# A change to a kernel

A Trainium2 kernel in raw Bass. Each change is traced through the code before it is run; then its result is given, and at the end why.

## The inputs

From the reference program:

~~~python
D_MODEL = 1024
BATCH = 1
SEQ = 512
DEPTH = 1
EPS = 1e-6
CHUNK = 128
SSD_INNER = D_MODEL
SSD_HEADDIM = 64
SSD_HEADS = SSD_INNER // SSD_HEADDIM
SSD_GROUPS = 2
SSD_STATE = 128
SSD_CONV = 4
SSD_CONV_DIM = SSD_INNER + 2 * SSD_GROUPS * SSD_STATE
LRU_WIDTH = D_MODEL
LRU_BLOCKS = 4
LRU_BLOCK = LRU_WIDTH // LRU_BLOCKS
LRU_CONV = 4
LRU_C = 8.0
RET_HEADS = 4
RET_QK_DIM = D_MODEL // (2 * RET_HEADS)
RET_V_DIM = D_MODEL // RET_HEADS
RET_WIDTH = RET_HEADS * RET_V_DIM
ROPE_BASE = 10000.0
FFN_DIM = 3 * D_MODEL
FFN_CONV = 3
N_BRANCHES = 3
IN_SPLITS = (SSD_INNER, SSD_CONV_DIM, SSD_HEADS, LRU_WIDTH, LRU_WIDTH,
             RET_HEADS * RET_QK_DIM, RET_HEADS * RET_QK_DIM, RET_WIDTH, RET_WIDTH,
             N_BRANCHES * D_MODEL)
IN_PROJ_DIM = sum(IN_SPLITS)
DEPTH_2 = 2
N_A_LAYERS = DEPTH_2 // 2
N_B_LAYERS = DEPTH_2 - N_A_LAYERS
D_FF = 2816
FFN_HALF = 0.5
MEM_TOKENS = 256
MEM_HEADS = 4
MEM_HEAD_DIM = 64
MEM_WIDTH = MEM_HEADS * MEM_HEAD_DIM
def setup_inputs(seed=0):
    out = dict(first_inputs(seed))
    for name, value in second_inputs(seed + 1).items():
        if name != "x":
            out[name + "_2"] = value
    return out
def setup_inputs(seed=0):
    import zlib
    import numpy as np
    out = dict(_drawn_inputs(seed))
    spreads = {}
    factors = {'ssd_conv_b': 2.708,
     'ssd_norm': 3.94,
     'lru_b_a': 8.0,
     'lru_b_i': 8.0,
     'norm_ffn': 2.726,
     'ffn_conv_b': 3.8,
     'mem_norm_g_2': 8.0,
     'g_mem_q_2': 8.0,
     'g_mem_k_2': 8.0,
     'g_q_lora_2': 8.0,
     'g_q_nope_2': 8.0,
     'g_q_rope_2': 8.0,
     'kv_norm_g_2': 8.0,
     'g_ckv_2': 8.0,
     'g_k_nope_2': 8.0,
     'g_k_rope_2': 8.0}
    for name, (base, spread) in spreads.items():
        noise = np.random.default_rng([zlib.crc32(name.encode()), seed]).standard_normal(out[name].shape)
        drawn = base * np.exp(spread * noise) if base else spread * noise
        out[name] = __import__('jax').numpy.asarray(drawn.astype(out[name].dtype))
    for name, factor in factors.items():
        out[name] = (out[name] * factor).astype(out[name].dtype)
    return out
~~~

## The kernel

This version passes the check below. Parts that the changes do not touch are left out, as marked.

~~~python
from contextlib import ExitStack
import numpy as np
import concourse.bass as bass
from concourse import mybir
F32 = mybir.dt.float32
F32R = mybir.dt.float32r
I32 = mybir.dt.int32
ALU = mybir.AluOpType
ACT = mybir.ActivationFunctionType
AX = mybir.AxisListType
P = 128
S = 512
D = 1024
DT = D // P
# ... lines 15 to 22 left out
LRU_BLOCKS, LRU_C = 4, 8.0
RET_HEADS, RET_DK = 4, 128
# ... lines 25 to 34 left out
STAGES = [
    ("lru_x", 8, 8, 0), ("gate1", 8, 8, 0), ("lru", 12, 24, 8), ("xbc", 12, 12, 0), ("dt", 1, 1, 0),
# ... lines 37 to 55 left out
ST, PANELS = schedule()
# ... lines 57 to 89 left out
VECS = [
    ("norm_mix", 8), ("ssd_conv_w", 48), ("ssd_conv_b", 12), ("ssd_dt_bias", 1), ("ssd_a_log", 1), ("ssd_d", 8),
# ... lines 92 to 108 left out
class Attention:
    def __init__(self, sems, heads, chunks, u0, t0, width, scale, pairs, probs, p_tok, scores, turned, outs, lag, stat, cat):
        (self.scored, self.max_ready, self.exp_done, self.prob_ready, self.pt_done, self.pt_copied, self.pv_done,
         self.pv_taken) = sems
        self.heads, self.chunks, self.u0, self.t0, self.width, self.scale = heads, chunks, u0, t0, width, scale
# ... lines 114 to 122 left out
    def columns(self, u, which, e=None):
# ... lines 124 to 140 left out
def build(nc, A, out):
    with ExitStack() as ctx:
        def sb(stack, name, shape, dt=F32):
            return stack.enter_context(nc.sbuf_tensor(name, shape, dt))
        def sem(name):
            return ctx.enter_context(nc.semaphore(name))
# ... lines 147 to 149 left out
        h_hi = sb(ctx, "h_hi", [P, DT, S], F32R)
        h_lo = sb(ctx, "h_lo", [P, DT, S], F32R)
        x = sb(ctx, "x", [P, DT, S])
        stage = sb(ctx, "stage", [P, 2, S])
        tmp = sb(ctx, "tmp", [P, 4, S])
        cpad = sb(ctx, "cpad", [P, 2, S + 4])
        acc = sb(ctx, "acc", [P, S])
        rstd = sb(ctx, "rstd", [P, S])
# ... lines 158 to 161 left out
        small = sb(ctx, "small", [P, 164])
        mat = {name: mats[:, j] for j, name in enumerate(MATS)}
        with ExitStack() as one:
# ... lines 165 to 198 left out
            spare = sb(one, "spare", [P, 2, S])
# ... lines 200 to 239 left out
        x_squares = [tmp[:, k] for k in range(4)] + [stage[:, k] for k in range(2)] + [acc[:], spare[:, 0]]
        by_token = lambda ap: ap.rearrange("p a (b n) -> p (a b) n", n=MEM)
        mem1_hi, mem1_lo = by_token(h_hi[:, 4:8]), by_token(h_lo[:, 4:8])
        mem_k1, mem_v1 = (spare[:, j].rearrange("p (a n) -> p a n", n=MEM) for j in range(2))
        mem_vt1 = rstd[:].rearrange("p (a n) -> p a n", n=MEM)
        cq_hi, cq_lo = h_hi[:, 0:3], h_lo[:, 0:3]
# ... lines 246 to 266 left out
        drained = sem("drained")
# ... lines 268 to 312 left out
        mem_att = [
            Attention(mem_sems, MEM_HEADS, 2, 0, 0, all_keys, MEM_D ** -0.5, True, probs, p_tok, (ps[:, 5], ps[:, 6]),
                      (ps[:, 7],), (ps[:, 4],), 1, 80, lambda t: (cat_hi[:, CONV_T + t], cat_lo[:, CONV_T + t])),
            Attention(mem_sems, MEM_HEADS, 2, MEM_HEADS * CH // 2, MEM_HEADS // 2, all_keys, MEM_D ** -0.5, True, mem_probs,
                      mem_p_tok, (ps[:, 2], ps[:, 3]), (ps[:, 1],), (ps[:, 0],), 1, 80,
                      lambda t: (h_hi[:, MLA_HEADS + t], h_lo[:, MLA_HEADS + t]))]
        mla_att = Attention(attention_sems("mla"), MLA_HEADS, 1, 0, 0, lambda u: P * (u % CH + 1), QK_DIM ** -0.5, False,
                            probs, p_tok, (ps[:, 5], ps[:, 6], ps[:, 2], ps[:, 3]), (ps[:, 7], ps[:, 1]),
                            (ps[:, 0], ps[:, 4]), 2, 144, lambda t: (h_hi[:, t], h_lo[:, t]))
        TAIL = 7
        IDENT, ONES = mat["ident"], mat["ones"]
        eps_col = small[:, 160:161]
# ... lines 325 to 327 left out
        def vcol(name, c, i=None, step=0):
            return col(vec, VCOL[name] + c, i, step)
# ... lines 330 to 386 left out
        def _(pool):
# ... lines 388 to 403 left out
            pool.dma_start(tmp[:], A["ret_decay"]).then_inc(side_loaded, 16)
# ... lines 405 to 426 left out
        def _(pe):
# ... lines 428 to 438 left out
            def bank_free(t, i=None, step=0):
                if t >= BANKS:
                    pe.wait_ge(drained, at(t - BANKS + 1, i, step))
# ... lines 442 to 470 left out
            def norm_sum(ready, value, cols=S, tiles=DT):
# ... lines 472 to 474 left out
                nc.tensor.matmul(ps[:, AUX, 0:cols], ONES, acc[:, 0:cols], start=True, stop=True).then_inc(ss_done, 1)
                norms[0] += 1
                hs[0] += tiles
            def late_sum(two=False):
                late[0] += DT
                norm_sum(tile_squared, late[0], tiles=0)
                if two:
                    nc.tensor.matmul(ps[:, AUX + 1], ONES, spare[:, 0], start=True, stop=True).then_inc(ss_done, 1)
# ... lines 483 to 492 left out
            def sums(*names):
                for name in names:
# ... lines 495 to 498 left out
                    for c in range(n.cols // P):
                        for j in range(n.tiles):
                            mm = nc.tensor.matmul(dst[:, n.heads * c:n.heads * c + n.heads],
                                                  tmp[:, n.slots[j], P * c:P * c + P], ones, start=j == 0, stop=j == n.tiles - 1)
                    mm.then_inc(aux_done, 1)
                    sum_at[name] = aux[0]
            def spread_norms(*names):
                for name in names:
# ... lines 507 to 509 left out
                    for c in range(n.cols // P):
                        for head in range(n.heads):
                            rows = slice(P // n.heads * head, P // n.heads * (head + 1))
                            k = n.stat(c, head)
                            mm = nc.tensor.matmul(dst[rows, P * c:P * c + P],
                                                  small[:, k:k + 1].to_broadcast([P, P // n.heads]), IDENT, start=True, stop=True)
# ... lines 516 to 519 left out
            def memory_sum(value):
                pe.wait_ge(acc_ready, value)
                nc.tensor.matmul(aux_tile()[:, 0:MEM], ONES, acc[:, 0:MEM], start=True, stop=True).then_inc(aux_done, 1)
# ... lines 523 to 532 left out
            def att_start(a, score, tiles):
                pe.wait_ge(aux_used, aux[0])
                pe.wait_ge(rms_done, norms[0])
                pe.wait_ge(drained, tiles)
# ... lines 537 to 569 left out
            gemm("gate1", h_hi, h_lo, (h_ready, h_tile))
            st, conv0 = ST["lru"], 0
            pe.wait_ge(const_loaded, 32)
            for b in range(LRU_BLOCKS):
# ... lines 574 to 582 left out
                for j in range(2):
                    tile_part(n + 1 + j, t + 4 + j, h_hi, h_lo, 0, 1, KB)
            gemm("xbc", h_hi, h_lo)
            tile_part(ST["dt"].n, ST["dt"].t, h_hi, h_lo, 0, 1, KB)
# ... lines 587 to 624 left out
            for hd in range(SSD_HEADS):
# ... lines 626 to 631 left out
                else:
                    tile_part(st.n + p, t + 1, h_hi, h_lo, 0, 1, KB)
# ... lines 634 to 639 left out
            gemm("z", h_hi, h_lo, groups=(0, 1))
            gemm("v", h_hi, h_lo, groups=[0])
            norm_sum(posted, ST["z"].s + 8)
            gemm("v", h_hi, h_lo, groups=[1])
            gemm("br0", br_hi, br_lo, (h_ready, h_tile))
            gemm("qk", h_hi, h_lo)
            for j in range(DT):
                tile_part(ST["g"].n + j, ST["g"].t + j, h_hi, h_lo, 0, 1, KB)
                dst = aux_tile()
                pe.wait_ge(drained, ST["qk"].t + j + 1)
                nc.tensor.matmul(dst, mat["pair_turn"], qk[:, j], start=True, stop=True).then_inc(aux_done, 1)
                dst = aux_tile()
                pe.wait_ge(drained, ST["v"].t + j + 1)
# ... lines 653 to 666 left out
            for hd in range(RET_HEADS):
# ... lines 668 to 679 left out
                for j in range(2):
                    tile_part(st.n + 2 * hd + j, st.t + 4 * hd + 2 + j, h_hi, h_lo, 0, 1, KB)
# ... lines 682 to 685 left out
            gemm("f1_in", h_hi, h_lo, new_x("wo"), after_first=late_sum)
            gemm("f1_out", mid1_hi, mid1_lo, (posted, lambda k: ST["f1_in"].s + k + 1), F1)
            def ffn(name, ready, two=False, h=(h_hi, h_lo), mid=(mid_hi, mid_lo)):
# ... lines 689 to 692 left out
            def memory_turned(drained_to, v_in):
                for j in range(2):
                    pe.wait_ge(drained, drained_to - 1 + j)
# ... lines 696 to 713 left out
            def conv_part(st, j, ready=None):
                tile_part(st.n + j, st.t + j, h_hi, h_lo, 0, 1, KB, ready=ready)
# ... lines 716 to 719 left out
            for j in range(2):
                tile_part(ST["qm0"].n + j, ST["qm0"].t + j, h_hi, h_lo, 0, 1, KB)
# ... lines 722 to 747 left out
            gemm("s1a_in0", h_hi, h_lo, new_x("s0b_out"), after_first=late_sum)
# ... lines 749 to 752 left out
            gemm("s1a_in", h_hi, h_lo)
            gemm("s1a_out", mid_hi, mid_lo, (posted, lambda k: ST["s1a_in0"].s + k + 1), F2)
            st = ST["mla_in"]
            for j in range(5):
                tile_part(st.n + j, st.t + j, h_hi, h_lo, 0, 1, KB, ready=new_x("s1a_out") if j == 0 else None)
# ... lines 758 to 777 left out
            for hd in range(MLA_HEADS):
                t = ST["v_turned"].t + hd
                bank_free(t)
                pe.wait_ge(drained, ST["ukv"].t + 2 * hd + 2)
# ... lines 782 to 810 left out
            pe.wait_ge(drained, ST["wo1"].t)
# ... lines 812 to 834 left out
            gemm("wo1", h_hi, h_lo, (mla_att.pv_taken, lambda k: min(max(k + 1, MLA_HEADS - 1), MLA_HEADS)),
                 more=(mem_att[1].pv_taken, lambda k: mem_att[1].t0 + k - MLA_HEADS + 1 if k >= MLA_HEADS else 0), groups=(0, 1))
            ffn("s1b", new_x("wo1"), h=(h2_hi, h2_lo), mid=(Joined(mid_hi, h_hi), Joined(mid_lo, h_lo)))
        @block.scalar
        def _(act):
# ... lines 840 to 847 left out
                nc.scalar.activation(w_hi[:, n % HL], raw[:, r], ACT.Copy).then_inc(hi_ready, 1)
            def drain(n, t, dst, i=None, step=0, tstep=0, func=ACT.Copy, rows=slice(0, P), cols=S, bias=0.0):
                act.wait_ge(panel_done, at(n + 1, i, step))
                nc.scalar.activation(dst, bank(t)[rows, 0:cols], func, bias=bias).then_inc(drained, 1)
            def stage_slot(s, i=None, step=0):
                if s >= 2:
                    act.wait_ge(posted, at(s - 1, i, step))
                return stage[:, s % 2]
            def gemm(name, dst, func=ACT.Copy, parts=1, groups=None):
                st = ST[name]
                def body(i, o):
                    for b in range(4):
                        for part in range(parts):
                            n = st.n + (4 * o + b) * parts + part
                            split(n + 1, i, 4 * parts)
                        drain(n, st.t + 4 * o + b, dst(4 * o + b, i), i, 4 * parts, 4, func)
                if groups is None:
                    repeat(act, name, 4, body)
                for o in groups or ():
                    body(None, o)
            def to_stage(name):
                return lambda c, i: stage_slot(ST[name].s + c, i, 4)
            def to_pad(name):
                def room(c, i):
                    cv = CV[name] + c
                    if cv >= 2:
                        act.wait_ge(conv_done, at(cv - 1, i, 4))
                    return cpad[:, cv % 2, 4:]
                return room
            def root(dim=D, cols=S, dst=rstd):
                act.wait_ge(ss_done, norms[0] + 1)
                nc.scalar.activation(dst[:, 0:cols], ps[:, AUX, 0:cols], ACT.Sqrt, bias=eps_col, scale=1.0 / dim)\
                    .then_inc(rms_done, 1)
                norms[0] += 1
            def square(name, tile):
                n = NORM[name]
                nc.scalar.activation(tmp[:, n.slots[0], 0:n.cols], tile, ACT.Square).then_inc(act_squared, 1)
            def roots(*names):
                for name in names:
                    n = NORM[name]
                    aux[0] += 1
                    act.wait_ge(aux_done, aux[0])
                    nc.scalar.activation(small[:, n.stats], ps[:, AUX + (aux[0] - 1) % 4, 0:n.stats.stop - n.stats.start],
                                         ACT.Sqrt, bias=eps_col, scale=1.0 / n.dim).then_inc(small_rms, 1)
            def memory_root(r):
                aux[0] += 1
                act.wait_ge(aux_done, aux[0])
                nc.scalar.activation(r[:, 0:MEM], ps[:, AUX + (aux[0] - 1) % 4, 0:MEM], ACT.Sqrt, bias=eps_col,
                                     scale=1.0 / D).then_inc(mem_rms, 1)
            def att_copy(a, u):
                w, hd, q = a.width(u), u // a.per_head, P * a.chunks * (u % a.per_head)
                act.wait_ge(a.pt_done, a.u0 + u + 1)
                src = a.turned[u % len(a.turned)][:, 0:a.chunks * w]
                nc.scalar.activation(a.p_tok[:, hd % 2, 0:w // P, q:q + P * a.chunks],
                                     src.rearrange("p (c n) -> p c n", n=P * a.chunks), ACT.Copy).then_inc(a.pt_copied, 1)
            def att_unit(a, u):
                w, slots = a.width(u), a.probs.shape[1]
                act.wait_ge(a.max_ready, a.u0 + u + 1)
                if u >= slots:
                    act.wait_ge(a.pt_done, a.u0 + u - slots + 1)
                for e in range(a.chunks):
                    ins = nc.scalar.activation(a.prob(u)[:, w * e:w * e + w], a.scores[u % a.ahead][:, w * e:w * e + w],
                                               ACT.Exp, bias=small[:, a.columns(u, 0, e)], scale=a.scale,
                                               accum_out=small[:, a.columns(u, 1, e)])
                ins.then_inc(a.exp_done, 1)
                if u >= a.lag:
                    att_copy(a, u - a.lag)
                if u == a.n - 1:
                    for late in range(a.n - a.lag, a.n):
                        att_copy(a, late)
            split(0)
            for k in range(DT):
                act.wait_ge(x_loaded[k], 16)
                nc.scalar.activation(x_squares[k], x[:, k], ACT.Square).then_inc(act_squared, 1)
            split(1)
            act.wait_ge(consts_ready, 1)
            root()
            split(2)
            nc.scalar.activation(small[0:16, 8:9], vcol("ssd_a_log", 0)[0:16], ACT.Exp).then_inc(sp_exp, 1)
            act.wait_ge(sp_in, 1)
            nc.scalar.activation(small[:, 24:32], small[:, 24:32], ACT.Exp).then_inc(sp_exp, 1)
            for n in range(2, ST["lru_x"].panels):
                split(n + 1)
            gemm("gate1", lambda c, i: pick(sg, c, i, 4), ACT.Sigmoid)
            st = ST["lru"]
            act.wait_ge(lam_ready, 1)
            for b in range(LRU_BLOCKS):
                n, t = st.n + 3 * b, st.t + 6 * b
                split(n + 1)
                for m in range(2):
                    if b:
                        act.wait_ge(posted, st.s + 2 * b - 1 + m)
# ... lines 940 to 946 stand in the diff
                for m in range(2):
                    act.wait_ge(lru_gate, 4 * b + m + 1)
                    nc.scalar.activation(spare[:, m], tmp[:, m], ACT.Sqrt).then_inc(lru_gate, 1)
                for j in range(2):
                    if j:
                        split(n + 3)
                    drain(n + 1 + j, t + 4 + j, stage_slot(st.s + 2 * b + j), func=ACT.Gelu_apprx_tanh)
            st = ST["xbc"]
            pad_of = to_pad("xbc")
            def silu(c, i=None):
                act.wait_ge(conv_done, at(CV["xbc"] + c + 1, i, 4))
                tile = pick(xbc, c, i, 4)
                nc.scalar.activation(tile, tile, ACT.Silu).then_inc(act_done, 1)
            def xbc_body(i, o):
                for b in range(4):
                    c = 4 * o + b
                    split(st.n + c + 1, i, 4)
                    drain(st.n + c, st.t + c, pad_of(c, i), i, 4, 4)
                    if c >= 2:
                        silu(c - 2, i)
            repeat(act, "xbc", 4, xbc_body, peel=True)
            silu(XBC - 2)
            silu(XBC - 1)
            n, t = ST["dt"].n, ST["dt"].t
            split(n + 1)
            drain(n, t, decay[0:16, 0, 0:S], func=ACT.Identity, rows=slice(0, 16), bias=vcol("ssd_dt_bias", 0)[0:16])
            act.wait_ge(sp_in, 2)
            nc.scalar.activation(decay[0:16, 0, S:2 * S], decay[0:16, 0, S:2 * S], ACT.Exp).then_inc(sp_exp, 1)
            gemm("br1", to_stage("br1"))
            st = ST["ssd_y"]
            aux[0] += 6 + DT + 1
            act.wait_ge(aux_used, aux[0])
            def pair_out(p):
                dst = stage_slot(st.s + p)
                act.wait_ge(y_done, 2 * p + 2)
                nc.scalar.activation(dst, bank(st.t + 2 * p), ACT.Copy).then_inc(drained, 1)
                drain(st.n + p, st.t + 2 * p + 1, sg[:, p])
            for hd in range(SSD_HEADS):
                act.wait_ge(bcast_done, hd + 1)
                if hd >= 2:
                    act.wait_ge(y_done, hd - 1)
                for b, cs in BANK_CHUNKS:
                    for c in cs:
                        o = OFF[c] - OFF[cs[0]]
                        ins = nc.scalar.activation(decay[:, hd % 2, OFF[c]:OFF[c] + WIDTH[c]], ps[:, b, o:o + WIDTH[c]],
                                                   ACT.Exp, bias=small[:, 80 + 16 * c + hd:81 + 16 * c + hd])
                    ins.then_inc(decay_done, 1)
                if hd % 2:
                    split(st.n + hd // 2 + 1)
                elif hd:
                    pair_out(hd // 2 - 1)
            pair_out(SSD_HEADS // 2 - 1)
            gemm("z", to_stage("z"), ACT.Silu)
            act.wait_ge(drained, st.t + st.tiles)
            for o in range(2):
                gemm("v", lambda c, i: pick(sgl, c, i, 4), groups=[o])
                half = sg[:, 4 * o:4 * o + 4]
                nc.scalar.activation(half, half, ACT.Sigmoid).then_inc(gate0_ready, 1)
                if o == 0:
                    root()
            gemm("br0", to_stage("br0"))
            gemm("qk", lambda c, i: pick(qk, c, i, 4))
            st = ST["g"]
            for j in range(DT):
                split(st.n + j + 1)
                aux[0] += 2
                act.wait_ge(aux_done, aux[0])
                drain(st.n + j, st.t + j, sgl[:, j], func=ACT.Silu)
            st = ST["ret_y"]
            for hd in range(RET_HEADS):
                split(st.n + 2 * hd + 1)
                for j in range(2):
                    k, t = 2 * hd + j, st.t + 4 * hd + j
                    dst = stage_slot(st.s + k)
                    act.wait_ge(ret_done, k + 1)
                    nc.scalar.activation(dst, bank(t), ACT.Copy).then_inc(drained, 1)
                for j in range(2):
                    k = 2 * hd + j
                    drain(st.n + k, st.t + 4 * hd + 2 + j, qk[:, hd + 4 * j], func=ACT.Sigmoid)
                    if j == 0:
# ... lines 1027 to 1030 left out
            def gates(name, func, ready, first=None):
                st = ST[name]
                early = EARLY.get(name, 0)
                def body(i, o):
                    for pr in range(2):
# ... lines 1036 to 1042 left out
                        nc.scalar.activation(tmp[:, s % 2], tmp[:, s % 2], func).then_inc(act_done, 1)
# ... lines 1044 to 1047 left out
            def silus(name, first=None):
                gates(name, ACT.Silu, lambda c, i: act.wait_ge(drained, at(ST[name].t + 2 * c + 1, i, 4)), first)
# ... lines 1050 to 1052 left out
            def two_roots():
# ... lines 1054 to 1056 left out
                nc.scalar.activation(spare[:, 1], spare[:, 1], ACT.Sqrt, bias=eps_col, scale=1.0 / D).then_inc(rms_done, 1)
                norms[0] += 1
            ffn("s0a", two_roots)
            for n in range(ST["conv0"].n, ST["mem0"].n):
# ... lines 1061 to 1063 left out
                if n == ST["conv1"].n:
                    memory_root(spare[:, 0])
            def memory(l, k, v_in, behind=None):
                st = ST[f"mem{l}"]
                act.wait_ge(drained, st.t)
# ... lines 1069 to 1100 left out
            act.wait_ge(drained, st.t)
            for g in range(3):
# ... lines 1103 to 1109 left out
                if g == 1:
                    memory_root(rstd)
# ... lines 1112 to 1123 left out
            act.wait_ge(drained, st.t - MLA_HEADS)
            squares_of(0)
            for hd in range(MLA_HEADS):
                act.wait_ge(v_turned, hd + 1)
                nc.scalar.activation(v_mla[:, :, P * hd:P * hd + P],
                                     bank(ST["v_turned"].t + hd).rearrange("p (c n) -> p c n", n=P), ACT.Copy)\
                    .then_inc(drained, 1)
            squares_of(1)
            for g in range(5):
# ... lines 1133 to 1140 left out
                if g == 2:
                    act.wait_ge(drained, st.t + 6)
                squares_of(g + 2)
            def behind(j):
                roots_of(5 + j)
                if j < 3:
                    act.wait_ge(drained, ST["mem1"].t + j + 1)
# ... lines 1148 to 1162 left out
        def _(dve):
# ... lines 1164 to 1166 left out
            def done(ins):
                steps.up(ins)
                dve.wait_ge(dve_step, steps.value())
# ... lines 1170 to 1182 left out
            def drained_tile(t, i=None, step=0):
                dve.wait_ge(drained, at(t + 1, i, step))
# ... lines 1185 to 1213 left out
            def square_sum(src, final, cols=S, scratch=None):
                sq = (tmp[:, 3] if scratch is None else scratch)[:, 0:cols]
                done(v.tensor_tensor(sq, src, src, ALU.mult))
                ins = v.tensor_tensor(acc[:, 0:cols], acc[:, 0:cols], sq, ALU.add)
# ... lines 1218 to 1221 left out
            def clear_acc():
                done(v.memset(acc[:], 0.0))
            def reciprocal_root(cols=S, r=rstd):
                dve.wait_ge(rms_done, norms[0] + 1)
                done(v.reciprocal(r[:, 0:cols], r[:, 0:cols]))
                norms[0] += 1
            def scaled(n, t, dst, i=None, step=0, scale=rstd[:]):
                dve.wait_ge(panel_done, at(n + 1, i, step))
                v.tensor_tensor(dst, bank(t), scale, ALU.mult).then_inc(drained, 1)
# ... lines 1231 to 1234 left out
            def normalise(src, gain, hi, lo, tiles=range(DT), cols=S, r=rstd):
                for k in tiles:
                    h = tmp[:, 2 + k % 2, 0:cols]
                    done(v.scalar_tensor_tensor(out=h, in0=src[:, k], scalar=gain(k), in1=r[:, 0:cols],
                                                op0=ALU.mult, op1=ALU.mult))
                    halves(hi[:, k], lo[:, k], h, h_ready)
            def convolve(dst, src, taps, weight, bias, c, i, step, final, first):
# ... lines 1242 to 1244 left out
                else:
                    done(v.tensor_scalar(dst, src[:, first:first + S], w[0], bias(c, i, step), ALU.mult, ALU.add))
                for k in range(1, taps):
                    ins = v.scalar_tensor_tensor(out=dst, in0=src[:, first + k:first + k + S], scalar=w[k], in1=dst,
                                                 op0=ALU.mult, op1=ALU.add)
# ... lines 1250 to 1253 left out
            def log1p_twice(n, z, w):
                done(v.tensor_scalar(z, n, 2.0, None, ALU.add))
                done(v.reciprocal(z, z))
# ... lines 1257 to 1260 left out
                for k in range(7, 0, -1):
                    done(v.scalar_tensor_tensor(out=n, in0=n, scalar=coef[k], in1=w, op0=ALU.add, op1=ALU.mult))
                done(v.scalar_tensor_tensor(out=n, in0=n, scalar=1.0, in1=z, op0=ALU.add, op1=ALU.mult))
# ... lines 1264 to 1270 left out
            def squares(name, *tiles):
                n = NORM[name]
                for j, tile in enumerate(tiles):
                    v.tensor_tensor(tmp[:, n.slots[j], 0:n.cols], tile, tile, ALU.mult).then_inc(sq_ready, 1)
            def reciprocals(*names):
                for name in names:
                    n = NORM[name]
                    aux[0] += 1
                    dve.wait_ge(small_rms, n.rooted)
                    v.reciprocal(small[:, n.stats], small[:, n.stats]).then_inc(aux_used, 1)
            def small_norm(name, tiles, gains):
                r = aux_tile()[:, 0:NORM[name].cols]
                for tile, gain in zip(tiles, gains):
                    ins = v.scalar_tensor_tensor(out=tile, in0=tile, scalar=gain, in1=r, op0=ALU.mult, op1=ALU.mult)
                ins.then_inc(aux_used, 1)
            def small_results():
                dve.wait_ge(aux_used, aux[0])
            def att_max(a, u):
                w = a.width(u)
                dve.wait_ge(a.scored, a.u0 + u + 1)
                done(v.tensor_reduce(small[:, a.columns(u, 3)], a.scores[u % a.ahead][:, 0:a.chunks * w].rearrange(
                    "p (e n) -> p e n", n=w), AX.X, ALU.max))
                v.tensor_scalar(small[:, a.columns(u, 0)], small[:, a.columns(u, 3)], -a.scale, None, ALU.mult)\
                    .then_inc(a.max_ready, 1)
            def att_out(a, tile):
                dve.wait_ge(a.pv_done, a.t0 + tile + 1)
                hi, lo = a.cat(tile)
                halves(hi, lo, a.outs[tile % len(a.outs)], a.pv_taken)
            def att_unit(a, u):
                for first in range(a.ahead - 1) if u == 0 else ():
                    att_max(a, first)
                w = a.width(u)
                dve.wait_ge(a.exp_done, a.u0 + u + 1)
                done(v.reciprocal(small[:, a.columns(u, 2)], small[:, a.columns(u, 1)]))
                for e in range(a.chunks):
                    prob = a.prob(u)[:, w * e:w * e + w]
                    ins = v.tensor_scalar(prob, prob, small[:, a.columns(u, 2, e)], None, ALU.mult)
                ins.then_inc(a.prob_ready, 1)
                if u + a.ahead - 1 < a.n:
                    att_max(a, u + a.ahead - 1)
                for hd in a.due(u, 1):
                    tile, _, last = a.tile(hd)
                    if last:
                        att_out(a, tile)
            def residual(scale, name, gain, base=None, to=(h_hi, h_lo)):
                st = ST[name]
                def post(c, i):
                    src = stage[:, (st.s + c) % 2]
                    xt = pick(x, c, i, 4)
                    if base is not None:
                        dve.wait_ge(x_again[c], 16)
                    old = xt if base is None else base[:, c]
                    ins = v.scalar_tensor_tensor(out=xt, in0=src, scalar=scale, in1=old, op0=ALU.mult, op1=ALU.add)
                    if gain is None:
                        ins.then_inc(posted, 1)
                        return
                    done(ins)
                    times_gain(pick(to[0], c, i, 4), pick(to[1], c, i, 4), xt, gain(c, i), posted)
                    square_sum(xt, tile_squared)
                return post
            v.memset(cpad[:, :, 0:4], 0.0)
            v.memset(eps_col, EPS)
            split(0)
            dve.wait_ge(gain_loaded, 16)
            for k in range(DT):
                dve.wait_ge(x_loaded[k], 16)
                times_gain(u_hi[:, k], u_lo[:, k], x[:, k], vcol("norm_mix", k), u_ready)
            split(1)
            dve.wait_ge(ones_loaded, 16)
            dve.wait_ge(const_loaded, 32)
            v.tensor_copy(ident_r[:], mat["ident"])
            v.tensor_copy(neg_r[:, 0], mat["neg_upper"])
            v.tensor_copy(neg_r[:, 1], mat["neg_lower"]).then_inc(consts_ready, 1)
            lam, neg, z, w = (small[:, o:o + 8] for o in (16, 24, 32, 40))
            done(v.tensor_scalar(lam, vec[:, VCOL["lru_lambda"]:VCOL["lru_lambda"] + 8], -1.0, None, ALU.mult))
            minus_abs(neg, lam)
            reciprocal_root()
            st = ST["lru_x"]
            for c in range(DT):
                pad = cpad[:, (CV["lru_x"] + c) % 2]
                if c:
                    split(st.n + c + 1)
                scaled(st.n + c, st.t + c, pad[:, 4:])
                drained_tile(st.t + c)
# ... lines 1355 to 1365 stand in the diff
            st = ST["lru"]
            for b in range(LRU_BLOCKS):
                n, t = st.n + 3 * b, st.t + 6 * b
                split(n + 1)
# ... lines 1370 to 1382 stand in the diff
                    if m == 0:
                        split(n + 3)
            def ssd_in(c, i):
                convolve(pick(xbc, c, i, 4), cpad[:, (CV["xbc"] + c) % 2], 4,
                         lambda k, c, i, s: vcol("ssd_conv_w", XBC * k + c, i, s),
                         lambda c, i, s: vcol("ssd_conv_b", c, i, s), c, i, 4, conv_done, 1)
            gemm("xbc", ssd_in, 3)
            split(ST["dt"].n + 1)
            raw_dt, neg = decay[0:16, 0, 0:S], decay[0:16, 0, S:2 * S]
            drained_tile(ST["dt"].t)
            minus_abs(neg, raw_dt)
            dve.wait_ge(sp_exp, 3)
            log1p_twice(neg, decay[0:16, 1, 0:S], decay[0:16, 1, S:2 * S])
            done(v.scalar_tensor_tensor(out=dt_rows[:, 0], in0=raw_dt, scalar=0.0, in1=neg, op0=ALU.max, op1=ALU.add))
            done(v.tensor_scalar(dt_rows[:, 1], dt_rows[:, 0], small[0:16, 9:10], None, ALU.mult))
            def first_branch(c, i):
                v.tensor_tensor(pick(x, c, i, 4), pick(sg, c, i, 4), stage[:, (ST["br1"].s + c) % 2], ALU.mult)\
                    .then_inc(posted, 1)
            gemm("br1", first_branch, 0)
            for c in range(CH):
                rows = slice(OFF[c], OFF[c] + WIDTH[c])
                done(v.tensor_tensor_scan(acs[:, rows], ONES[0:16, 0:1].to_broadcast([16, WIDTH[c]]),
                                          dt_rows[:, 1, P * c:S], 0.0, ALU.mult, ALU.add))
            halves(acs_hi[:], acs_lo[:], acs[:], acs_ready)
            for g in range(SSD_GROUPS):
                for cs in ((0,), (1, 3), (2,)):
                    src, o = aux_tile(), 0
                    for c in cs:
                        ins = v.tensor_copy(cb[:, g, OFF[c]:OFF[c] + WIDTH[c]], src[:, o:o + WIDTH[c]])
                        o += WIDTH[c]
                    ins.then_inc(aux_used, 1)
            for j in range(DT):
                src = aux_tile()
                v.tensor_copy(xs_tok[:, :, P * j:P * j + P], src.rearrange("p (c n) -> p c n", n=P)).then_inc(aux_used, 1)
            src = aux_tile()
            done(v.tensor_copy(small[:, 16:80], src[:, 0:64]))
            v.tensor_scalar(small[:, 80:144], src[:, 64:128], -1.0, None, ALU.mult).then_inc(aux_used, 1)
            st = ST["ssd_y"]
            def pair_in(p):
                drained_tile(st.t + 2 * p)
                v.scalar_tensor_tensor(out=xbc[:, p], in0=xbc[:, p], scalar=vcol("ssd_d", p), in1=stage[:, (st.s + p) % 2],
                                       op0=ALU.mult, op1=ALU.add).then_inc(posted, 1)
            for hd in range(SSD_HEADS):
                dve.wait_ge(decay_done, 3 * hd + 3)
                g = hd * SSD_GROUPS // SSD_HEADS
                for c in range(CH):
                    rows = slice(OFF[c], OFF[c] + WIDTH[c])
                    ins = v.scalar_tensor_tensor(out=decay[:, hd % 2, rows], in0=decay[:, hd % 2, rows],
                                                 scalar=small[:, 16 + 16 * c + hd:17 + 16 * c + hd], in1=cb[:, g, rows],
                                                 op0=ALU.mult, op1=ALU.mult)
                ins.then_inc(m_ready, 1)
                if hd and hd % 2 == 0:
                    pair_in(hd // 2 - 1)
            pair_in(SSD_HEADS // 2 - 1)
            clear_acc()
            def gate_z(c, i):
                y = pick(xbc, c, i, 4)
                done(v.tensor_tensor(y, y, stage[:, (ST["z"].s + c) % 2], ALU.mult))
                square_sum(y, posted)
            def next_branch(name, split_out=False, gate=lambda c, i: pick(sg, c, i, 4)):
                def post(c, i):
                    part, m = tmp[:, 2 + c % 2], pick(x, c, i, 4)
                    done(v.tensor_tensor(part, gate(c, i), stage[:, (ST[name].s + c) % 2], ALU.mult))
                    ins = v.tensor_tensor(m, m, part, ALU.add)
                    if split_out:
                        done(ins)
                        halves(pick(mg_hi, c, i, 4), pick(mg_lo, c, i, 4), m, posted)
                    else:
                        ins.then_inc(posted, 1)
                return post
            gemm("z", gate_z, 2)
            gemm("v", None, 0, groups=[0])
            reciprocal_root()
            gemm("v", None, 0, groups=[1], before=lambda c: normalise(
                xbc, lambda k: vcol("ssd_norm", k), br_hi, br_lo, range(2 * (c - 4), 2 * (c - 4) + 2)))
            dve.wait_ge(gate0_ready, 2)
            gemm("br0", next_branch("br0"), 1)
            gemm("qk", None, 0)
            dve.wait_ge(side_loaded, 32)
            for j in range(DT):
                split(ST["g"].n + j + 1)
                turned = aux_tile()
                scale = 1.0 if j < RET_HEADS else RET_DK ** -0.5
                q = qk[:, j]
                done(v.scalar_tensor_tensor(out=turned, in0=turned, scalar=scale, in1=rope_r[:, 1], op0=ALU.mult, op1=ALU.mult))
                done(v.scalar_tensor_tensor(out=q, in0=q, scalar=scale, in1=rope_r[:, 0], op0=ALU.mult, op1=ALU.mult))
                v.tensor_tensor(q, q, turned, ALU.add).then_inc(aux_used, 1)
# ... lines 1470 to 1472 left out
            def mask(hd):
# ... lines 1474 to 1476 left out
                for c in range(CH):
                    b, o = whole[c]
                    ins = v.tensor_tensor(scores[:, hd % 2, OFF[c]:OFF[c] + WIDTH[c]], ps[:, b, o:o + WIDTH[c]],
                                          tmp[:, hd, 0:WIDTH[c]], ALU.mult)
                ins.then_inc(ret_masked, 1)
            mask(0)
            for hd in range(RET_HEADS):
# ... lines 1484 to 1486 left out
                for j in range(2):
                    k = 2 * hd + j
                    drained_tile(st.t + 4 * hd + j)
                    square_sum(stage[:, (st.s + k) % 2], acc_ready if j else None, scratch=spare[:, 0])
# ... lines 1491 to 1493 left out
                for j in range(2):
                    k = 2 * hd + j
                    y = spare[:, j]
                    done(v.tensor_tensor(y, stage[:, (st.s + k) % 2], rstd[:], ALU.mult))
# ... lines 1498 to 1501 left out
            x_gemm("wo", residual(1.0, "wo", lambda c, i: vcol("norm_ffn", c, i, 4), x_in), 3, groups=(0, 1))
            def two_halves(name, first_half, mid, first=None, scale=rstd[:], behind=None):
                st = ST[name]
                early = EARLY.get(name, 0)
                def body(i, o):
                    for pr in range(2):
                        n, t, s = st.n + 4 * o + 2 * pr, st.t + 4 * o + 2 * pr, st.s + 2 * o + pr
                        c, g = 2 * o + pr, tmp[:, s % 2]
# ... lines 1510 to 1517 left out
                        scaled(n + 1, t + 1, stage[:, s % 2], i, 4, scale)
# ... lines 1519 to 1525 left out
            def f1_conv(n, t, c, g, i):
# ... lines 1527 to 1529 left out
                convolve(g, cpad[:, cv % 2], 3, lambda k, c, i, s: vcol("ffn_conv_w", F1 * k + c, i, s),
                         lambda c, i, s: vcol("ffn_conv_b", c, i, s), c, i, 2, conv_done, 2)
            repeat(dve, "f1_in", 4, two_halves("f1_in", f1_conv, lambda c, i: (pick(mid1_hi, c, i, 2), pick(mid1_lo, c, i, 2)),
                                              reciprocal_root), (steps, 8), True)
            def gain2(l, which):
                return lambda k, i=None: vcol("norm_g_2", 8 * (3 * l + which) + k, i, 4)
            def unnormed(c, i):
                xt, z, final, gain = pick(x, c, i, 4), tmp[:, 2], vcol("norm_final", c, i, 4), gain2(0, 0)(c, i)
                done(v.tensor_tensor(xt, xt, stage[:, (ST["f1_out"].s + c) % 2], ALU.add))
                done(v.tensor_scalar(z, xt, final, None, ALU.mult))
                times_gain(pick(h_hi, c, i, 4), pick(h_lo, c, i, 4), z, gain, posted)
                square_sum(xt, None)
                done(v.tensor_tensor(z, z, z, ALU.mult))
                v.tensor_tensor(spare[:, 0], spare[:, 0], z, ALU.add).then_inc(tile_squared, 1)
            clear_acc()
            done(v.memset(spare[:, 0], 0.0))
            x_gemm("f1_out", unnormed, 6, parts=3)
            def two_roots():
                reciprocal_root()
                dve.wait_ge(ss_done, norms[0] + 1)
                done(v.tensor_tensor(spare[:, 1], ps[:, AUX + 1], rstd[:], ALU.mult))
                v.tensor_tensor(spare[:, 1], spare[:, 1], rstd[:], ALU.mult).then_inc(ms_ready, 1)
                split(ST["s0a_in"].n + EARLY["s0a_in"])
                reciprocal_root(r=spare[:, 1])
                done(v.tensor_tensor(spare[:, 1], spare[:, 1], rstd[:], ALU.mult))
            def norm_x(c):
                for k in range(4 * c, 4 * c + 4) if c < 2 else ():
                    ins = v.scalar_tensor_tensor(out=x[:, k], in0=x[:, k], scalar=vcol("norm_final", k), in1=rstd[:],
# ... lines 1558 to 1560 left out
            def swiglu(name, first=None, scale=rstd[:], behind=None, cut=None):
                def mid(c, i):
                    c += 4 * (name == "s1a_in")
                    if cut and c >= 2 * cut:
                        return pick(h_hi, c - 2 * cut, i, 2), pick(h_lo, c - 2 * cut, i, 2)
                    return pick(mid_hi, c, i, 2), pick(mid_lo, c, i, 2)
                repeat(dve, name, 4, two_halves(name, lambda n, t, c, g, i: scaled(n, t, g, i, 4, scale), mid,
                                                first, scale, behind), (steps, 4), first is not None, cut)
            def ffn(name, gain, first=reciprocal_root, scale=rstd[:], behind=None, cut=None):
                swiglu(name + "_in", first, scale, behind, cut)
# ... lines 1571 to 1578 left out
            def memory_rms(r):
                aux[0] += 1
                dve.wait_ge(mem_rms, 1 if r is not rstd else 2)
                v.reciprocal(r[:, 0:MEM], r[:, 0:MEM]).then_inc(aux_used, 1)
                dve.wait_ge(aux_used, aux[0])
            def memory_input(l, mem, r, hi, lo, tiles):
                for k in tiles:
                    h = acc[:, MEM * (k % 2):MEM * (k % 2) + MEM]
                    done(v.scalar_tensor_tensor(out=h, in0=mem[:, k], scalar=vcol("mem_norm_g_2", 8 * l + k),
# ... lines 1588 to 1594 left out
            def memory_gain(which, l):
                return [vcol(f"g_mem_{which}_2", l)]
            ffn("s0a", gain2(0, 1), two_roots, spare[:, 1], norm_x)
            gc, conv = tmp[:, 0], tmp[:, 1]
            def conv_part(st, j, part, head):
# ... lines 1600 to 1607 left out
                if part == 1:
                    done(v.tensor_tensor(cpad[:, j % 2, 4:], gc, stage[:, 0], ALU.mult))
                    convolve(conv, cpad[:, j % 2], 3, lambda k, c, i, s: vcol("conv_w_2", CONV_T * k + c, i, s), None,
# ... lines 1611 to 1621 left out
            r = spare[:, 0]
# ... lines 1623 to 1656 left out
            def kv_input(c):
                for k in range(2 * c, 2 * c + 2):
                    times_gain(h2_hi[:, k], h2_lo[:, k], x[:, k], vcol("kv_norm_g_2", k), h_ready)
# ... lines 1660 to 1675 left out
            small_norm("ckv", [ckv[:, 0], ckv[:, 1]], [vcol("g_ckv_2", 0), vcol("g_ckv_2", 1)])
            small_norm("krope", [krope[:, 0]], [vcol("g_k_rope_2", 0)])
# ... lines 1678 to 1689 left out
            small_norm("cq", [cq[:, k] for k in range(3)], [vcol("g_q_lora_2", k) for k in range(3)])
# ... lines 1691 to 1695 left out
            memory_rms(rstd)
            split(ST["ukv"].n + 3)
            def turn(tile):
# ... lines 1699 to 1701 left out
                v.tensor_tensor(tile, tile, turned, ALU.add).then_inc(aux_used, 1)
            gk, gq, gr = vcol("g_k_nope_2", 0), vcol("g_q_nope_2", 0), vcol("g_q_rope_2", 0)
# ... lines 1704 to 1710 left out
            for g in range(5):
                if g < 4:
                    memory_input(1, mem_x1, rstd, mem1_hi, mem1_lo, range(2 * g, 2 * g + 2))
# ... lines 1714 to 1723 left out
            done(v.tensor_scalar(angle, angle, vcol("inv_freq", 0), None, ALU.mult))
            def rotary_table(k, quarter):
                done(v.tensor_scalar(turns, angle, 1.0 / (2 * np.pi), quarter, ALU.mult, ALU.add))
                done(v.tensor_scalar(turns, turns, magic, magic, ALU.add, ALU.subtract))
                done(v.scalar_tensor_tensor(out=part, in0=turns, scalar=-c1, in1=angle, op0=ALU.mult, op1=ALU.add))
                done(v.scalar_tensor_tensor(out=part, in0=turns, scalar=-c2, in1=part, op0=ALU.mult, op1=ALU.add))
                done(v.scalar_tensor_tensor(out=part, in0=turns, scalar=-c3, in1=part, op0=ALU.mult, op1=ALU.add))
                done(v.tensor_scalar(part, part, quarter * 2 * np.pi, 3.1415925, ALU.add, ALU.min))
# ... lines 1732 to 1769 left out
def wide(w, to=P):
# ... lines 1771 to 1773 left out
def weight_stream(I):
    w = I["w_in"][0]
    names = [("z", 1024), ("xbc", 1536), ("dt", 16), ("lru_y", 1024), ("lru_x", 1024), ("qk", 1024), ("v", 1024), ("g", 1024),
             ("gate0", 1024), ("gate1", 1024), ("gate2", 1024)]
# ... lines 1778 to 1802 left out
    stream = [panels_of(part["lru_x"]), panels_of(part["gate1"]), *lru, panels_of(part["xbc"]), panels_of(wide(part["dt"])),
# ... lines 1804 to 1840 left out
    I = {k: np.asarray(a) for k, a in inputs.items()}
# ... lines 1842 to 1845 left out
        I[name] = np.concatenate([I[name].reshape(-1), np.zeros(P - SSD_HEADS, np.float32)])
    for name in ("g_mem_q_2", "g_mem_k_2", "g_q_rope_2", "g_k_rope_2"):
        I[name] = np.repeat(I[name].reshape(-1, 1, 64), 2, 1)
# ... lines 1849 to 1861 left out
~~~

## The check

Each version is built for the chip and then run in the instruction-level simulator with its race detector on. The run must end, and the outputs must be finite and agree with the reference within bounds. A version can fail by a data race, a semaphore race, a deadlock, NaN or inf, wrong values, a read of memory that it has not written, or a refusal by the build. The simulator fills memory that was never written with NaN and refuses most reads of bytes that still belong to an earlier tile.

## Change 1, to the kernel above

~~~diff
--- before.py
+++ after.py
@@ -940,7 +940,6 @@
                     for g, name in enumerate(("lru_b_a", "lru_b_i")):
                         drain(n, t + 2 * m + g, tmp[:, m + 2 * g], func=ACT.Sigmoid, bias=vcol(name, 2 * b + m))
                     act.wait_ge(drained, t + 2 * m + 1)
-                    nc.scalar.activation((acc, rstd)[m][:], tmp[:, m], ACT.Exp, scale=small[:, 48 + 2 * b + m:49 + 2 * b + m])
                     nc.scalar.activation(tmp[:, m], tmp[:, m], ACT.Tanh, scale=small[:, 2 * b + m:2 * b + m + 1])\
                         .then_inc(lru_gate, 1)
                 split(n + 2)
@@ -1355,11 +1354,11 @@
                 convolve(xb[:, c], pad, 4, lambda k, c, i, s: vcol("lru_conv_w", 8 * k + c, i, s),
                          lambda c, i, s: vcol("lru_conv_b", c, i, s), c, None, 4, None, 1)
                 halves(xb_hi[:, c], xb_lo[:, c], xb[:, c], conv_done)
-                normalise(x, lambda k: vcol("norm_mix", k), h_hi, h_lo, [c])
+                if c < DT // 2:
+                    normalise(x, lambda k: vcol("norm_mix", k), h_hi, h_lo, (2 * c, 2 * c + 1))
             dve.wait_ge(sp_exp, 2)
             log1p_twice(neg, z, w)
             done(v.scalar_tensor_tensor(out=neg, in0=lam, scalar=0.0, in1=neg, op0=ALU.max, op1=ALU.add))
-            v.tensor_scalar(small[:, 48:56], neg, -LRU_C, None, ALU.mult)
             v.tensor_scalar(small[:, 0:8], neg, LRU_C / 2, None, ALU.mult).then_inc(lam_ready, 1)
             done(v.tensor_scalar(small[0:16, 9:10], small[0:16, 8:9], -1.0, None, ALU.mult))
             gemm("gate1", None, 0)
@@ -1370,13 +1369,16 @@
                 split(n + 2)
                 for m in range(2):
                     j = 2 * b + m
-                    a, u, root_t = (acc, rstd)[m][:], tmp[:, 2 + m], spare[:, m]
+                    q, u, root_t = (acc, rstd)[m][:], tmp[:, 2 + m], spare[:, m]
                     dve.wait_ge(lru_gate, 4 * b + 1 + m)
                     done(v.tensor_tensor(u, u, xb[:, j], ALU.mult))
+                    done(v.tensor_scalar(q, tmp[:, m], 1.0, None, ALU.add))
+                    done(v.reciprocal(q, q))
                     dve.wait_ge(lru_gate, 4 * b + 3 + m)
-                    done(v.scalar_tensor_tensor(out=root_t, in0=a, scalar=1.0, in1=root_t, op0=ALU.add, op1=ALU.mult))
+                    done(v.scalar_tensor_tensor(out=root_t, in0=root_t, scalar=2.0, in1=q, op0=ALU.mult, op1=ALU.mult))
                     done(v.tensor_tensor(u, u, root_t, ALU.mult))
-                    done(v.tensor_tensor_scan(root_t, a, u, 0.0, ALU.mult, ALU.add))
+                    done(v.tensor_scalar(q, q, 2.0, -1.0, ALU.mult, ALU.add))
+                    done(v.tensor_tensor_scan(root_t, q, u, 0.0, ALU.mult, ALU.add))
                     drained_tile(t + 4 + m)
                     done(v.tensor_tensor(root_t, root_t, stage[:, (st.s + j) % 2], ALU.mult))
                     halves(br_hi[:, j], br_lo[:, j], root_t, posted)
~~~

### Trace

1. The diff, in order.
   - ACT, `lru`: the Exp that wrote `(acc, rstd)[m]` from `tmp[:, m]` with scale `small[:, 48 + 2b + m]` is removed. It carried no increment of its own. The Tanh, in place on `tmp[:, m]` with `.then_inc(lru_gate, 1)`, stays.
   - DVE, `lru_x`: `normalise` moves from tile `[c]` on 8 trips to tiles `(2c, 2c+1)` on trips 0 to 3. It touches `x`, `rstd`, `tmp[:, 2:4]`, `h_hi`, `h_lo` and `h_ready`.
   - DVE: the write of `small[:, 48:56]` is removed.
   - DVE, `lru`: `a` becomes `q` in `acc` or `rstd`. Two instructions are added before the `lru_gate` wait at 4b+3+m, the product with the root changes, and `q` is rewritten as `2q - 1` before the scan.

2. Does the new algebra give the same numbers? `small[:, 0:8]` is `neg * LRU_C / 2`, that is 4·sp, so T = tanh(4·sp·r). The removed Exp had scale -8·sp and gave a = exp(-2·4·sp·r).
   - The identity is a = (1-T)/(1+T) = 2/(1+T) - 1.
   - The new code forms q = T+1, then q = 1/(1+T), later q = 2q-1, which is a.
   - The input factor was (a+1)·sqrt(T) = 2·sqrt(T)/(1+T). The new line computes `(root_t * 2.0) * q` with q = 1/(1+T), the same value.
   - The order is right: the product reads q before the rewrite, and the scan reads it after.

3. Is there a loss of precision, or a division by zero? sp is a softplus and r a sigmoid, so T is non-negative and 1+T lies in [1, 2]; the reciprocal is finite. Rounding of 1+T and of q leaves an absolute error of about 1e-7 in a. Near a = 0.999 a scan multiplies a steady error by at most about 1000, to about 1e-4, and rounding errors are not steady. The removed Exp was itself approximate: the Trainium skill's ScalarE page measures exp off by up to 165 ULP. No overflow can arise, and a large discrepancy is not visible.

4. Is T in `tmp[:, m]` when DVE first reads it? Per b, `lru_gate` rises 4 times: Tanh m=0 gives 4b+1, Tanh m=1 gives 4b+2, Sqrt m=0 gives 4b+3, Sqrt m=1 gives 4b+4.
   - DVE waits `4 * b + 1 + m` and then reads `tmp[:, m]` in the new `tensor_scalar`. For b=0, m=0 the wait is 1; for b=2, m=1 it is 10; for b=3, m=1 it is 14. Each is met only once that Tanh is done.
   - ACT's Sqrt reads the same tile and writes `spare[:, m]`. Two reads of SBUF do not conflict.

5. Could ACT overwrite `tmp[:, m]` before DVE's new read? The next writer is the sigmoid drain of b+1, behind `act.wait_ge(posted, st.s + 2 * b - 1 + m)`. For b=1, m=0 that is st.s+1, the post of tile 0; for b=3, m=1 it is st.s+6, the post of tile 5 = 2·2+1. The post comes from the last `halves` of that tile, after the new read in DVE order and after its `done`. The write-after-read is closed for every b.

6. The i-gate drain into `tmp[:, m + 2]` now directly precedes Tanh, with Exp gone. Could DVE read `u` early? DVE relies on Tanh's increment following the earlier drain. The skill's PSUM page gives ScalarE as a strict FIFO queue, and engine updates fire on completion. The Tanh's own operand is covered by `act.wait_ge(drained, t + 2 * m + 1)`, the count after drain t+2m. The removed Exp had no wait or increment, so no fence goes with it.

7. `acc` and `rstd` now have DVE as writer. Who else still uses them?
   - `acc` was `x_squares[6]`, written by ACT and summed before `root()`, with `ss_done` then `rms_done`; DVE passed `rms_done` in `reciprocal_root()`. So DVE's first write is ordered after it.
   - `rstd` is read by `scaled` and `normalise`, all on DVE before `gate1`. `q` at m=1 comes afterwards, behind many `done` waits.
   - The next ACT write of `rstd`, `root()` in the `v` loop, waits `ss_done`, which PE raises after `norm_sum(posted, ST["z"].s + 8)`, far behind the LRU posts. `clear_acc` is DVE's own.

8. Read-after-write on DVE. The skill's VectorE page warns that its drain does not make this safe on the same engine. Here each of `q = T+1`, the reciprocal, the product, `u * root_t`, `2q-1` and the scan is wrapped in `done`, which waits `dve_step`. The product also follows the wait 4b+3+m, so Sqrt has landed in `root_t`.

9. The moved `normalise`. Trip 0 handles tiles 0 and 1, trip 1 tiles 2 and 3, trip 3 tiles 6 and 7.
   - `rstd` is ready from `reciprocal_root()` before the loop. All of `x` was waited for in the `x_loaded[k]` loop.
   - The slots are tmp 2 for even k and tmp 3 for odd k; the slot is reused two tiles later with a `done` of the next tile in between, on one engine.
   - `h_ready` still rises in order 0 to 7, so the `gate1` wait per k means the same tile and the total is the same.
   - `h_hi` is its own allocation. The former trip 0 already wrote `h_hi[:, 0]` while PE still had lru_x tiles 1 to 7 to run. The helper `halves` is left out.
   - The loop gains no wait, so no cycle of waits arises.

10. ACT's first writes to `tmp[:, 2:4]` in `lru` come after `act.wait_ge(lam_ready, 1)`, and that increment follows the whole DVE loop. The moved scratch use is closed.

11. Is `small[:, 48:56]` needed by another reader? The printed reader was the Exp; a later `small[:, 16:80]` copy writes it before the `16 + 16 * c + hd` reads. `small[:, 0:8]` still reads `neg` after a `done` and carries `lam_ready`.

12. Legality: `tensor_scalar` with immediates, `reciprocal` and `scalar_tensor_tensor` run on full 128-partition fp32 SBUF tiles from partition 0. No new space is taken.

13. Weighing: nothing found fails. The riskiest new access is DVE's read of `tmp[:, m]`, closed before by `dve.wait_ge(lru_gate, 4 * b + 1 + m)` and after by ACT's wait on `posted`. The forecast is a pass, with a small remainder for left-out helpers.

Verdict before the run: it passes the check (chance of passing: 92 in 100).

### Result

The version failed with a semaphore race.

~~~text
SemaphoreRace: Activation (I-11541) increments semaphore 131:drained from 6 to 7 and is not ordered after DVE (I-14077)'s wait for it >= 6, which can be met by DVE (I-14075) (incremented it to 6) and also by this update: on hardware the wait may pass after either.
~~~

## Trying a fix

The message says DVE's wait for `drained` >= 6 (I-14077) can count either DVE's increment to 6 (I-14075) or Activation's increment I-11541. In `lru_x`, `scaled` followed by `drained_tile(st.t + c)` gives this wait at c = 5. The Activation update is likely the first `gate1` drain. Formerly PE's `h_ready` wait for tile 7 held that drain until trip 7. The line `normalise(..., (2 * c, 2 * c + 1))` now supplies all eight tiles by trip 3, so Activation can join the count during later trips. One repair is to order Activation's drains after the DVE loop. The existing `lam_ready` increment follows that loop; its wait stands after `gate1` and belongs before it. Waiting for `drained` alone would leave the last convolution unordered. No other printed handover slips likewise.

~~~diff
--- before.py
+++ after.py
@@ -929,7 +929,7 @@
             for n in range(2, ST["lru_x"].panels):
                 split(n + 1)
+            act.wait_ge(lam_ready, 1)
             gemm("gate1", lambda c, i: pick(sg, c, i, 4), ACT.Sigmoid)
             st = ST["lru"]
-            act.wait_ge(lam_ready, 1)
             for b in range(LRU_BLOCKS):
                 n, t = st.n + 3 * b, st.t + 6 * b
~~~

Every Activation increment of `drained` now follows `lam_ready`, and so all eight DVE increments and their waits. The DVE path to `lam_ready` needs Activation only for splits up to 8 and both `sp_exp` increments, all issued earlier, so no cycle shows. The later LRU uses remain behind the same wait, and no space is added. What remains is a dependency inside the left-out split helpers, or a second fault from PE starting `gate1` sooner. Chance of passing: 87 in 100.

The patched version passed the check.

The pass confirms that ordering Activation's first `gate1` drain behind DVE's loop removes the race; the patched version was not run on a chip. It cures the fault but orders more than needed: Activation's `gate1` splits and drains now also wait for the last convolution and the softplus code. A wait for `drained` at `ST["gate1"].t` in the same place would be narrower. "Waiting for `drained` alone would leave the last convolution unordered" is no ground against it for this race: an increment ordered after the eight that DVE's waits count is safe, even if it is not ordered after the last wait. "needs Activation only for splits up to 8 and both `sp_exp` increments": `root()` is needed too, and the split count guesses at left-out helpers.

## Why change 1 failed

For a wait for at least a count, where every increment is 1 as here, an increment that it did not count is safe only when it is ordered after the wait, or after the increments that the wait counted. Before the change, the last `h` tile came after DVE's last `drained_tile`, so every ACT drain did too.

A chip could be harmed: an ACT increment from 5 to 6 would let `convolve` on trip 5 read `pad` before `scaled` lands, and the skill's VectorE page says its drain does not protect that read. The reported increment from 6 to 7 carries the same harm one trip on: it already meets the wait for 7 on trip 6, before that trip's `scaled` lands. The message reports the race, not wrong values.

The trace in hindsight. Step 9 went wrong. It checked the moved `normalise` for data, slots and deadlock, and of the count it said "`h_ready` still rises in order 0 to 7, so the `gate1` wait per k means the same tile and the total is the same". The values do agree. What was assumed is that the time at which they are reached carried no ordering.

DVE's `scaled` and ACT's `drain` both end in `.then_inc(drained, 1)`. DVE still waits on that counter on trips 4 to 7, after the new last `h` tile, while ACT's `drain` has only `act.wait_ge(panel_done, ...)`. Following `h_ready` through `gate1` to that increment would have shown no printed wait that orders it after all of those.

`bank_free` does not close the gap unless BANKS is 1. If it is 4, as the four AUX banks suggest, tile 8 needs only `drained` at 5.

No step visited `drained` as a counter with two incrementing engines. The patched version supplies the missing order through `lam_ready`, which step 10 had used only for the scratch tiles. The arithmetic of step 2 and the `posted` counts of step 5 hold.

To carry over. When a producer's work is moved earlier and two engines increment one counting semaphore, follow the newly early consumer to its own increment and check that, for every wait for a lower count on that counter, it still comes after the wait or after the increments that the wait counts.
